# A change to a kernel

A Trainium2 kernel in Tile for eight cores. Each change is traced through the code before it is run; then its result is given, and at the end why.

## The inputs

From the reference program:

~~~python
D_MODEL = 1024
BATCH = 1
SEQ = 256
DEPTH = 2
N_A_LAYERS = DEPTH // 2
N_B_LAYERS = DEPTH - N_A_LAYERS
HEAD_DIM = 64
N_HEADS = D_MODEL // HEAD_DIM
DECAY_LORA = 64
AAA_LORA = 64
GATE_LORA = 160
N_SHIFT_MIX = 6
GN_EPS = 64e-5
RMS_EPS = 1e-6
SB_BLOCK = 128
N_GROUPS = 4
EXPERTS_PER_GROUP = 4
N_EXPERTS = N_GROUPS * EXPERTS_PER_GROUP
TOP_K_INNER = 2
D_EXPERT = 256
kernel_name = "yoco_rwkv7_stickbreak_hmoe"
_drawn_inputs = setup_float32
def setup_float32(seed: int = 0) -> dict:
    key = jax.random.key(0)
    ks = iter(jax.random.split(key, 48))
    C, H, N = D_MODEL, N_HEADS, HEAD_DIM
    nA, nB = N_A_LAYERS, N_B_LAYERS
    G, E, NE, F = N_GROUPS, EXPERTS_PER_GROUP, N_EXPERTS, D_EXPERT
    def nrm(shape, scale):
        return jax.random.normal(next(ks), shape, jnp.float32) * scale
    def unif(shape, lo, hi):
        return jax.random.uniform(next(ks), shape, jnp.float32, lo, hi)
    return {
        "x": nrm((BATCH, SEQ, C), 1.0),
        "norm_mix": 1.0 + nrm((DEPTH, C), 0.02),
        "norm_ffn": 1.0 + nrm((DEPTH, C), 0.02),
        "norm_kv": 1.0 + nrm((C,), 0.02),
        "norm_final": 1.0 + nrm((C,), 0.02),
        "rw_mix": unif((nA, N_SHIFT_MIX, C), 0.0, 1.0),
        "rw_w_rkv": nrm((nA, 3, C, C), C ** -0.5),
        "rw_w0": unif((nA, C), -5.0, -1.0),
        "rw_w1": nrm((nA, C, DECAY_LORA), C ** -0.5),
        "rw_w2": nrm((nA, DECAY_LORA, C), 0.1 * DECAY_LORA ** -0.5),
        "rw_a0": nrm((nA, C), 0.1),
        "rw_a1": nrm((nA, C, AAA_LORA), C ** -0.5),
        "rw_a2": nrm((nA, AAA_LORA, C), 0.1 * AAA_LORA ** -0.5),
        "rw_g1": nrm((nA, C, GATE_LORA), C ** -0.5),
        "rw_g2": nrm((nA, GATE_LORA, C), GATE_LORA ** -0.5),
        "rw_k_k": 0.85 + nrm((nA, C), 0.05),
        "rw_k_a": 1.0 + nrm((nA, C), 0.05),
        "rw_r_k": nrm((nA, H, N), 0.1),
        "rw_lnx_w": 1.0 + nrm((nA, C), 0.02),
        "rw_lnx_b": nrm((nA, C), 0.02),
        "rw_w_out": nrm((nA, C, C), C ** -0.5),
        "w_kv": nrm((C, 2 * C), C ** -0.5),
        "sb_w_q": nrm((nB, C, C), C ** -0.5),
        "sb_w_out": nrm((nB, C, C), C ** -0.5),
        "moe_w_group": nrm((DEPTH, C, G), C ** -0.5),
        "moe_b_group": nrm((DEPTH, G), 0.01),
        "moe_w_inner": nrm((DEPTH, C, G, E), C ** -0.5),
        "moe_b_inner": nrm((DEPTH, G, E), 0.01),
        "moe_w_gate": nrm((DEPTH, NE, C, F), C ** -0.5),
        "moe_w_up": nrm((DEPTH, NE, C, F), C ** -0.5),
        "moe_w_down": nrm((DEPTH, NE, F, C), F ** -0.5),
    }
def setup_float32(seed=0):
    import zlib
    import numpy as np
    out = dict(_drawn_inputs(seed))
    spreads = {}
    factors = {'norm_kv': 3.517,
     'norm_final': 8.281,
     'rw_w1': 6.683,
     'rw_w2': 6.596,
     'rw_lnx_w': 2.965,
     'rw_lnx_b': 2.845,
     'moe_b_group': 3.046,
     'moe_b_inner': 7.629}
    for name, (base, spread) in spreads.items():
        noise = np.random.default_rng([zlib.crc32(name.encode()), seed]).standard_normal(out[name].shape)
        drawn = base * np.exp(spread * noise) if base else spread * noise
        out[name] = __import__('jax').numpy.asarray(drawn.astype(out[name].dtype))
    for name, factor in factors.items():
        out[name] = (out[name] * factor).astype(out[name].dtype)
    return out
def setup_inputs():
    return {k: jnp.asarray(v).astype(jnp.bfloat16) for k, v in setup_float32(0).items()}
~~~

## The kernel

This version passes the check below. Parts that the changes do not touch are left out, as marked.

~~~python
import math
import numpy as np
import ml_dtypes
import concourse.bass as bass
from concourse import mybir
BF = mybir.dt.bfloat16
F32 = mybir.dt.float32
U8 = mybir.dt.uint8
HF = mybir.dt.float16
AF = mybir.ActivationFunctionType
OP = mybir.AluOpType
AX = mybir.AxisListType
ET = mybir.EngineType
G8 = [list(range(8))]
ALL = ("core_a", "core_b", "hbm")
GRP = ("core_a", "core_b")
TAB_E = "exp_and_others"
TAB_L = "natural_log_exp_and_others"
def input_shard_spec():
    return {
        "rw_w_rkv": (None, None, None, ALL),
        "rw_w0": (None, ALL),
# ... lines 23 to 38 left out
def kernel(tc, ins, outs):
# ... lines 40 to 43 left out
    with tc.sbuf_pool(name="sb", bufs=1) as sb, tc.psum_pool(name="ps", bufs=1) as psp, \
            tc.manual_schedule(engines={ET.Activation, ET.PE, ET.DVE, ET.SP}):
        rw = tc.alloc_tile_pool(name="rw", bufs=1)
        cur = [sb]
        def T(shape, name, dt=BF):
            return cur[0].tile(shape, dt, name=name)
        turn = [0]
        def PS(dt=F32, k=None):
            if k is None:
                k = turn[0] % 8
                turn[0] += 1
            return psp.tile([128, 512 if dt == F32 else 1024], dt, name="bank%d" % k, tag="bank%d" % k)
        act.preload_act_table_set(TAB_L)
        P = np.arange(128)[:, None]
# ... lines 58 to 60 left out
        LV = (1, 2, 4, 8, 16, 32, 64)
# ... lines 62 to 81 left out
        xt = rw.tile([128, 2, 1024], BF, name="xt")
# ... lines 83 to 92 left out
        w1 = rw.tile([128, 8, 64], BF, name="w1")
        a1 = rw.tile([128, 8, 64], BF, name="a1")
        g1 = rw.tile([128, 8, 160], BF, name="g1")
        wrkv = rw.tile([128, 3, 8, 128], BF, name="wrkv")
        def load_rkv(n):
            sp.dma_start(out=wrkv[:, n], in_=ins["rw_w_rkv"][0, n].rearrange("(p j) n -> p j n", j=8))
# ... lines 99 to 111 left out
        cut = T([128, 5 * 128], "cut", U8)
# ... lines 113 to 123 left out
        gffn = T([128, 2, 8], "gffn")
        sp.dma_start(out=gffn[:], in_=ins["norm_ffn"].rearrange("l (p j) -> p l j", j=8))
        wo = [T([128, 1024], "wo0"), T([128, 1024], "wo1")]
# ... lines 127 to 142 left out
        def load_moe(l, es=range(4), down=True):
            for e in es:
                sp.dma_start(out=wgate[:, l, e], in_=ins["moe_w_gate"][l, e].rearrange("(p j) f -> p j f", j=8))
                sp.dma_start(out=wup[:, l, e], in_=ins["moe_w_up"][l, e].rearrange("(p j) f -> p j f", j=8))
            if down:
                sp.dma_start(out=wdn[:, l], in_=ins["moe_w_down"][l].rearrange("e f c -> f e c"))
# ... lines 149 to 157 left out
        def C(n):
            o, w = where[n]
            return cbt[:, o:o + w]
        ident, bdh, bd64, ones1k = C("ident"), C("bdh"), C("bd64"), C("ones1k")
        ntri, mbias = C("ntri"), C("mbias")
        identh, cmat = ch[:, 0:128], ch[:, 128:256]
        m3 = cut[:, 256:640].rearrange("p (a s) -> p a s", a=3)
        mab = cut[:, 0:256].rearrange("p (a s) -> p a s", a=2)
        eps_rms, eps_gn = cf[:, 0:1], cf[:, 1:2]
# ... lines 167 to 172 left out
        identf = T([128, 128], "identf", F32)
        pool.tensor_copy(identf[:], identh)
        def v2(ap):
            return ap.rearrange("p (t s) -> p t s", t=2)
# ... lines 177 to 192 left out
        for m in LV:
# ... lines 194 to 198 left out
            else:
                pool.memset(Zs[m][:], 0.0)
        def dummy(bank, n, k=512):
            for _ in range(n):
                pe.matmul(bank[:, 0:k], lhsT=warm[:, 0:128], rhs=warm[:, 0:k], start=True, stop=True)
# ... lines 204 to 227 left out
        def tbank(j):
            b, o = place[j]
            return bt[b][:, o * 256:(o + 1) * 256]
# ... lines 231 to 247 left out
        def bmix(n, w):
            return mixv[:, n, :].unsqueeze(2).to_broadcast([128, 8, w])
# ... lines 250 to 254 left out
        for a, b in ((0, 2), (2, 4), (4, 6), (6, 8)):
            dve.tensor_tensor(xx[:, a:b, 1:256], hn[:, a:b, 0:255], hn[:, a:b, 1:256], OP.subtract)
        def mix_r(js):
            for j in js:
                act.activation(wrq[:, 0, j, :], wrkv[:, 0, j, :], AF.Copy, scale=mixf[:, 0, j:j + 1])
        mix_r(range(5))
        def mul_g(js):
            for j in js:
                act.activation(xg[:, j, :], xx[:, j, :], AF.Copy, scale=mixf[:, 5, j:j + 1])
# ... lines 264 to 270 left out
        def mm_hn(out, w):
            return [lambda j=j: pe.matmul(out, lhsT=w[:, j], rhs=hn[:, j, :], start=(j == 0), stop=False, skip_group_check=True) for j in range(8)]
        def mm_xx(out, w):
            return [lambda j=j: pe.matmul(out, lhsT=w[:, j], rhs=xx[:, j, :], start=False, stop=(j == 7), skip_group_check=True) for j in range(8)]
        def run(l, n=None):
            for _ in range(len(l) if n is None else min(n, len(l))):
                l.pop(0)()
        def flat(ap):
            return ap.rearrange("p j m c -> p j (m c)")
        pk, pwa, pr = PS(k=4), PS(k=5), PS(k=6)
        for j in range(5, 8):
            dve.tensor_scalar(wrq[:, 0, j, :], wrkv[:, 0, j, :], mixf[:, 0, j:j + 1], None, OP.mult)
        def make_xg(js):
            for j in js:
                dve.scalar_tensor_tensor(xg[:, j, :], xx[:, j, :], mixf[:, 5, j:j + 1], hn[:, j, :], OP.mult, OP.add)
# ... lines 286 to 327 left out
        tha = T([128, 256], "tha", F32)
        act.activation(tha[:], pzb[:, 0:256], AF.Tanh, bias=cvf[:, 8:9], scale=0.5)
        run(mm_xx(pr[:, 0:256], wrq[:, 0]))
        mv_ = mm_hn(pv[:, 0:256], wrkv[:, 2]) + mm_xx(pv[:, 0:256], wrq[:, 2])
        run(mv_, 1)
        bb = T([128, 256], "bb", F32)
        def half(t):
            return slice(t * 128, (t + 1) * 128)
        def norm_k(t):
            dve.tensor_tensor(kh[:, half(t)], kh[:, half(t)], prn[:, half(t)], OP.mult)
        def make_bb(t):
            dve.scalar_tensor_tensor(bb[:, half(t)], tha[:, half(t)], 1.0, kh[:, half(t)], OP.add, OP.mult)
        for t in range(2):
# ... lines 341 to 343 left out
            dve.tensor_tensor(cbias[:, t, :], cz[:, t, 64:65].to_broadcast([128, 2]), cf[:, 2:4], OP.mult)
            act.activation(E1[:, t, 0:129], cz[:, t, 0:129], AF.Exp, scale=-C0, bias=cbias[:, t, 0:1])
            act.activation(E2[:, t, 0:129], cz[:, t, 0:129], AF.Exp, scale=C0, bias=cbias[:, t, 1:2])
        norm_k(1)
        make_bb(0)
# ... lines 349 to 352 left out
        KT = T([128, 2, 128], "KT")
        AR = T([128, 2, 2, 128], "AR")
        BT = T([128, 2, 128], "BT")
# ... lines 356 to 374 left out
        def chunk_mats(t, h):
            hs = slice(64 * h, 64 * h + 64)
            b = pMr[t][h] = PS(k=(0, 4, 3, 6)[2 * t + h])
            pe.matmul(b[:, 0:128], lhsT=BT[hs, t, :], rhs=AR[hs, t, 1, :], start=True, stop=True)
            pe.matmul(b[:, 128:384], lhsT=KT[hs, t, :], rhs=AR[hs, t].rearrange("p a s -> p (a s)"), start=True, stop=True)
        def chunk_evac(t, h, half):
            p = pMr[t][h][:, 0:384].rearrange("p (a s) -> p a s", a=3)
            if half == 0:
                dve.copy_predicated(MMr[:, t, h, 1], m3[:, 1], p[:, 1])
            else:
                dve.copy_predicated(MMr[:, t, h, 0::2], m3[:, 0::2], p[:, 0::2])
        pW, pWt = [PS(k=5), PS(k=2)], [PS(k=1), PS(k=7)]
        def W_(t, h):
            return pW[t][:, h * 128:(h + 1) * 128]
        def Wt_(t, h):
            return pWt[t][:, h * 128:(h + 1) * 128]
        def ev(ap, m):
            return ap.rearrange("p h (q u c) -> p h q u c", u=2, c=m)[:, :, :, 0, :]
        def ev1(ap, m):
            return ap.rearrange("p (q u c) -> p q u c", u=2, c=m)[:, :, 0, :]
        for t in range(2):
            for h in range(2):
                pe.matmul(W_(t, h), lhsT=MMab[:, t, h, :], rhs=ident, start=(h == 0), stop=False, skip_group_check=True)
            for h in range(2):
                pe.matmul(Wt_(t, h), lhsT=ident, rhs=MMab[:, t, h, :], start=(h == 0), stop=False, skip_group_check=True)
            if t == 0:
                run(mv_, 2)
        wr = sb.tile([128, 2, 8, 20], BF, name="wr")
        pool.tensor_copy(wr[:, :, :, 0:4], wg_[:].rearrange("p l (j g) -> p l j g", g=4))
        pool.tensor_copy(wr[:, :, :, 4:20], wi_[:].rearrange("p l (j g) -> p l j g", g=16))
        Vc = T([128, 2, 128], "Vc", HF)
        ABK = T([128, 3, 128], "ABK")
        AMV = T([128, 2, 2, 128], "AMV")
# ... lines 408 to 413 left out
        h0 = sb.tile([128, 8, 32], F32, name="h0")
        WT = T([128, 2, 2, 128], "WT")
        def sig(i, step):
            np_ = (128, 32)[i]
            o = eg[0:np_, i, :]
            if step == 0:
                act.activation(o, pg[i][0:np_, 0:256], AF.Exp, scale=-1.0)
            elif step == 1:
                act.activation(o, o, AF.Ln, bias=1.0)
            else:
                act.activation((sg1, sg2)[i][:], o, AF.Exp, scale=-1.0)
        def gap(li, t):
# ... lines 426 to 454 left out
            if (li, t) == (4, 0):
                chunk_evac(0, 1, 0)
                pg[0] = PS(k=0)
                lg.extend(mm_g(pg[0][:, 0:256], 0, 128))
                run(lg, 2)
            if (li, t) == (4, 1):
# ... lines 461 to 463 left out
            if (li, t) == (5, 0):
                ptr[0] = PS(BF, k=4)
                pe.transpose(ptr[0][:, 0:128], AR[:, 1, 0, :], ident)
                pe.transpose(ptr[0][:, 128:256], BT[:, 0, :], ident)
                pe.transpose(ptr[0][:, 256:384], KT[:, 0, :], ident)
                run(lg, 2)
            if (li, t) == (5, 1):
# ... lines 471 to 475 left out
            if (li, t) == (6, 1):
# ... lines 477 to 480 left out
                pg[1] = PS(k=2)
                lg.extend(mm_g(pg[1][0:32, 0:256], 128, 160))
                run(lg, 4)
                pmv[0] = PS(k=0)
# ... lines 485 to 494 left out
        def pmv_mm(t):
            for h in range(2):
                q = 2 * t + h
                pe.matmul(pmv[0][:, q * 64:(q + 1) * 64], lhsT=MMr[:, t, h, 1, :], rhs=Vc[:, t, h * 64:h * 64 + 64], start=True, stop=True)
        def mm_g(out, a, b):
            return [lambda j=j: pe.matmul(out, lhsT=g1[:, j, a:b], rhs=xg[:, j, :], start=(j == 0), stop=(j == 7), skip_group_check=True) for j in range(8)]
        for li, m in enumerate(LV):
            nb = 64 // m
            Z = Zs[m]
            wt = MMab if m == 1 else WT
            for t in range(2):
                wv_ = ev(pW[t][:, 0:256].rearrange("p (h s) -> p h s", h=2), m)
                dve.tensor_tensor(ev(Z[:, t], m), wv_, C("lvm%d" % m).rearrange("p (q c) -> p q c", c=m).unsqueeze(1).to_broadcast([128, 2, nb, m]), OP.mult)
                for h in range(2):
                    pe.matmul(Wt_(t, h), lhsT=Z[:, t, h, :], rhs=wt[:, t, h, :], start=False, stop=False, skip_group_check=True)
                if m == 64:
                    for h in range(2):
                        pe.matmul(Wt_(t, h), lhsT=ident, rhs=ident, start=False, stop=True, skip_group_check=True)
                else:
                    for h in range(2):
                        pe.matmul(ev1(W_(t, h), m), lhsT=wt[:, t, h, :], rhs=ev(Z[:, t], m)[:, h], start=False, stop=False, skip_group_check=True)
                act.copy(WT[:, t], pWt[t][:, 0:256].rearrange("p (h s) -> p h s", h=2))
                gap(li, t)
        px, px1, pst = PS(k=5), PS(k=7), PS(k=4)
        XU = T([128, 2, 2, 128], "XU")
# ... lines 520 to 528 left out
        for h in range(2):
            hs = slice(64 * h, 64 * h + 64)
            pe.matmul(pst[hs, 0:64], lhsT=ABK[:, 2, hs], rhs=Vc[:, 0, hs], start=True, stop=False)
        for h in range(2):
            hs = slice(64 * h, 64 * h + 64)
            pe.matmul(pst[hs, 0:64], lhsT=ABK[:, 1, hs], rhs=XU[:, 0, h, 64:128], start=False, stop=True)
        for h in range(2):
            hs = slice(64 * h, 64 * h + 64)
# ... lines 537 to 542 left out
        YR = T([128, 128], "YR")
        dve.tensor_tensor(YR[:], pyr[:, 0:128], AR[:, 1, 1, :], OP.add)
        py = [PS(k=6), PS(k=5)]
        for t in range(2):
            for h in range(2):
                hs = slice(64 * h, 64 * h + 64)
                o = py[t][hs, 0:128]
                pe.matmul(o, lhsT=Vc[:, t, hs], rhs=MMr[:, t, h, 2, :], start=True, stop=False, skip_group_check=True)
                pe.matmul(o, lhsT=XU[:, t, h, 64:128], rhs=MMr[:, t, h, 0, :], start=False, stop=(t == 0), skip_group_check=True)
        pgs = PS(k=2)
        pe.matmul(pgs[:, 0:256], lhsT=g2a[:], rhs=sg1[:], start=True, stop=False)
        pe.matmul(py[1][:, 0:128], lhsT=S1[:], rhs=YR[:], start=False, stop=True, skip_group_check=True)
        wbk = PS(k=1)
        ysq = T([128, 2, 128], "ysq")
# ... lines 557 to 560 left out
        yg = sb.tile([128, 8, 32], HF, name="yg")
        sig(1, 2)
        act.activation(ysq[:, 0], py[0][:, 0:128], AF.Square)
        act.activation(ysq[:, 1], py[1][:, 0:128], AF.Square)
        pe.matmul(pgs[:, 0:256], lhsT=g2b[:], rhs=sg2[:], start=False, stop=True)
        for t in range(2):
            pe.matmul(pvr[t][:, 0:128], lhsT=bd64, rhs=ysq[:, t], start=True, stop=True)
        for t in range(2):
            act.activation(rg[:, t], pvr[t][:, 0:128], AF.Ln, bias=eps_gn)
        for t in range(2):
            act.activation(rg[:, t], rg[:, t], AF.Exp, scale=-0.5)
# ... lines 572 to 578 left out
        for t in range(2):
            dve.tensor_tensor(yg[:, 4 * t:4 * t + 4], y1[:, t].rearrange("p (s f) -> p s f", s=4),
                              qg[:, t * 128:(t + 1) * 128].rearrange("p (s f) -> p s f", s=4), OP.add)
        pxo = PS(BF, k=3)
        for j in range(8):
            pe.transpose(pxo[:, j * 32:(j + 1) * 32], xo[:].rearrange("p (q j) -> p j q", j=8)[:, j, :], ident[0:32, 0:32])
        act.copy(h0[:], pxo[:, 0:256].rearrange("p (j t) -> p j t", j=8))
        dummy(wbk, 4)
        rw.release()
        cur[0] = mp = tc.alloc_tile_pool(name="mp", bufs=1, reuse_waits="tile")
        id32 = ident[0:32, 0:32]
        class Phase:
            def __init__(self, *outs_, stream=None):
                self.cm = tc.collective(replica_groups=G8, shared_outs=[o[:] for o in outs_], sems=len(outs_))
                self.cc = self.cm.__enter__()
                self.sems = iter(self.cc.sems)
            def send(self, o, i, **kw):
                s = next(self.sems)
                self.cc.wait_inc(s, self.cc.remote_dma_broadcast_einops(o, i, remote_sem=s, **kw), acquire=[o])
            def gather(self, o, i):
                self.send(o, i, repeat="R p f -> S p R f")
            def scatter(self, o, i):
                self.send(o, i, rearrange="R p S f -> S p R f")
            def close(self):
                self.cm.__exit__(None, None, None)
        def pieces(dt):
            return (0, 4), (4, 8)
        def reduce_rows(ph, rc, partial, h, name, dt, fill, after):
            cut = pieces(dt)
            pout = [T([128, 8, hi - lo, 32], "pout%d%s" % (lo, name), dt) for lo, hi in cut]
            pd = {}
            def evac(j):
                i = int(j >= cut[1][0])
                src = pd[j][:, 0:256].rearrange("p (s t) -> p s t", s=8)
                if j % 2 == 0:
                    dve.tensor_copy(pout[i][:, :, j - cut[i][0], :], src)
                else:
                    act.copy(pout[i][:, :, j - cut[i][0], :], src)
                if j == cut[i][1] - 1:
                    ph.scatter(rc[i][:], pout[i][:].rearrange("p s j t -> p s (j t)"))
            partial(pd, evac)
            pr_ = [PS(), PS()]
            for i, (lo, hi) in enumerate(cut):
                pe.matmul(pr_[i][:, 0:32 * (hi - lo)], lhsT=identf[:], rhs=h[:, lo:hi, :].rearrange("p j t -> p (j t)"),
                          start=True, stop=False, skip_group_check=True)
            wb = PS()
            rows, rest = [], []
            for i, (lo, hi) in enumerate(cut):
                dummy(wb, fill[i])
                w = 32 * (hi - lo)
                for r in range(8):
                    pe.matmul(pr_[i][:, 0:w], lhsT=ident if dt == BF else identh, rhs=rc[i][:, r, :], start=False, stop=(r == 7), skip_group_check=True)
                rows.append(pr_[i][:, 0:w].rearrange("p (j t) -> p j t", t=32))
                rest.append(after(i, lo, hi, rows[i]))
                if dt == BF:
                    rest.pop(0)()
            for f in rest:
                f()
            dummy(wb, fill[2])
            return rows
        def stream(ph, bufs, partial, h, gains, name, dt, fill, l=None):
            rc, za, rB = bufs[0:2], bufs[2:4], bufs[4]
            cut = pieces(dt)
            hg = T([128, 8, 32], "hg" + name, HF)
            sq = T([128, 8, 32], "sq" + name)
            pB, pl = PS(), PS()
            hm = T([128, 8, 32], "hm" + name, F32)
            def after(i, lo, hi, rows):
                js = slice(lo, hi)
                if gains is not None:
                    dve.tensor_tensor(hg[:, js], rows, gains[:, js].unsqueeze(2).to_broadcast([128, hi - lo, 32]), OP.mult)
                else:
                    dve.tensor_copy(hg[:, js], rows)
                ph.gather(za[i][:].rearrange("p r j t -> p r (j t)"), hg[:, js].rearrange("p j t -> p (j t)"))
                act.activation(sq[:, js], rows, AF.Square)
                def pe_part():
                    if l is not None:
                        for j in range(lo, hi):
                            pe.matmul(pl[0:32, 0:20], lhsT=hg[:, j, :], rhs=wr[:, l, j, :], start=(j == 0), stop=(j == 7), skip_group_check=True)
                        for j in range(lo, hi):
                            pe.matmul(pl[0:32, 32:33], lhsT=sq[:, j, :], rhs=ones1k[:, 0:1], start=False, stop=(j == 7), skip_group_check=True)
                    for j in range(lo, hi):
                        pe.matmul(pB[:, 0:32], lhsT=ones1k, rhs=sq[:, j, :], start=(j == 0), stop=(j == 7), skip_group_check=True)
                return pe_part
            rows = reduce_rows(ph, rc, partial, h, name, dt, fill, after)
            rs4 = T([32, 1], "rs4" + name, F32)
            rstd = T([128, 32], "rstd" + name, F32)
            rsi = T([32, 1], "rsi" + name, F32)
            if l is not None:
                act.activation(rsi[:], pl[0:32, 32:33], AF.Ln, bias=eps_rms[0:32, :])
                act.activation(rs4[:], rsi[:], AF.Exp, scale=-0.5)
            act.activation(rstd[:], pB[:, 0:32], AF.Ln, bias=eps_rms)
            act.activation(rstd[:], rstd[:], AF.Exp, scale=-0.5)
            ph.gather(rB[:], rstd[:])
            if l == 0:
                with tc.issue_after(ph.cc.last_trigger.ins):
                    fold(wqs, wq, gmix[:, 1, :])
                    fold(wks, wk, gkv[:])
            if l is None:
                for i in range(2):
                    act.copy(hm[:, cut[i][0]:cut[i][1]], rows[i])
                return hm
            act.activation(rsi[:], rsi[:], AF.Exp, scale=0.5)
            lg = T([32, 20], "lg" + name, F32)
            dve.scalar_tensor_tensor(lg[:], pl[0:32, 0:20], rs4[:], brow[:, l, :], OP.mult, OP.add)
            gmax = T([32, 1], "gmax" + name, F32)
            dve.tensor_reduce(gmax[:], lg[:, 0:4], axis=AX.X, op=OP.max)
            off_ = T([32, 4], "off" + name, F32)
            dve.tensor_scalar(off_[:], lg[:, 0:4], gmax[:], -1e30, OP.is_lt, OP.mult)
# ... lines 688 to 693 left out
            sg = T([32, 1], "sg" + name, F32)
            act.activation(eg_[:], d[:], AF.Exp, accum_out=sg[:])
            m8 = T([32, 8], "m8" + name, F32)
            dve.max(m8[:], ilf)
            d2 = T([32, 16], "d2" + name, F32)
            dve.tensor_scalar(d2[:], ilf, m8[:, 0:1], None, OP.subtract)
            e2 = T([32, 16], "e2" + name, F32)
            act.activation(e2[:], d2[:], AF.Exp)
            dve.tensor_tensor(sg[:], sg[:], rsi[:], OP.mult)
            for i in range(2):
                act.copy(hm[:, cut[i][0]:cut[i][1]], rows[i])
            em = T([32, 16], "em" + name, F32)
            s2 = T([32, 1], "s2" + name, F32)
            dve.scalar_tensor_tensor(em[:], ilf, m8[:, 1:2], e2[:], OP.is_ge, OP.mult, accum_out=s2[:])
            den = T([32, 1], "den" + name, F32)
            dve.tensor_tensor(den[:], sg[:], s2[:], OP.mult)
            dve.reciprocal(den[:], den[:])
            diag = T([32, 16, 32], "diag" + name)
            dve.scalar_tensor_tensor(diag[:], em[:].unsqueeze(2).to_broadcast([32, 16, 32]), den[:],
                                     id32.unsqueeze(1).to_broadcast([32, 16, 32]), OP.mult, OP.mult)
            return hm, diag
        def out_proj(src, w):
            def partial(pd, evac):
                for j in range(8):
                    pd[j] = PS()
                    pe.matmul(pd[j][:, 0:256], lhsT=w[:].rearrange("p (q j) -> p j q", j=8)[:, j, :],
                              rhs=src[:].rearrange("p s t -> p (s t)"), start=True, stop=True)
                    evac(j)
            return partial
        def buffers(name, dt, gate):
            r = [T([128, 8, 32 * (hi - lo)], "rc%d%s" % (lo, name), dt) for lo, hi in pieces(dt)]
            r += [T([128, 8, hi - lo, 32], "za%d%s" % (lo, name), HF) for lo, hi in pieces(dt)]
            r += [T([128, 8, 32], "rB" + name, F32)]
            return r + ([T([128, 8, 128], "gx" + name)] if gate else [])
        def acc(za, dt):
            (_, n), _ = pieces(dt)
            return lambda j: za[int(j >= n)][:, :, j - n * int(j >= n), :]
        def toks(ap):
            return ap.rearrange("p (r t) -> p r t", r=8)
        def moe(l, ph, bufs, diag, name):
            za, rB, gx = acc(bufs[2:4], HF), bufs[4], bufs[5]
            gp, up = [], []
            def gateup(e, js, which=(0, 1)):
                for i in which:
                    w = (wgate, wup)[i]
                    for j in js:
                        pe.matmul((gp, up)[i][e][:, 0:256], lhsT=w[:, l, e, j, :], rhs=za(j), start=(j == 0), stop=(j == 7))
            def new():
                gp.append(PS())
                up.append(PS())
            hh = T([128, 4, 256], "hh" + name)
            def buf(n, dt=BF):
                return mp.tile([128, 256], dt, name=n, tag=n, bufs=4)
            gs, th, s1, ug = [None] * 4, [None] * 4, [None] * 4, [None] * 4
            def scaled(e):
                gs[e], th[e] = buf("gs", F32), buf("th", F32)
                dve.tensor_tensor(toks(gs[e][:]), toks(gp[e][:, 0:256]), rB[:], OP.mult)
            def sigm(e, i):
                if i == 0:
                    act.activation(th[e][:], gs[e][:], AF.Exp, scale=-1.0)
                elif i == 1:
                    act.activation(th[e][:], th[e][:], AF.Ln, bias=1.0)
                else:
                    act.activation(th[e][:], th[e][:], AF.Exp, scale=-1.0)
            def silu(e, eng=dve):
                s1[e] = buf("s1")
                eng.tensor_tensor(s1[e][:], th[e][:], gs[e][:], OP.mult)
            def gated(e, eng=dve):
                ug[e] = buf("ug")
                dve.tensor_tensor(toks(ug[e][:]), toks(up[e][:, 0:256]), gx[:, :, 32 * e:32 * e + 32], OP.mult)
                return eng.tensor_tensor(hh[:, e, :], s1[e][:], ug[e][:], OP.mult)
            new()
            gateup(0, range(4))
            gateup(0, range(4, 8))
            scaled(0)
            sigm(0, 0)
            new()
            gateup(1, range(8), (0,))
            gateup(1, range(4), (1,))
            pgb = PS()
            pe.matmul(pgb[:], lhsT=onesb[0:32, :], rhs=diag[:].rearrange("t g k -> t (g k)"), start=True, stop=True)
            gateup(1, range(4, 8), (1,))
            scaled(1)
            gb = T([128, 4, 2, 128], "gb" + name)
            act.copy(gb[:, :, 0, :], pgb[:].rearrange("p (g f) -> p g f", g=4))
            dve.tensor_copy(gb[:, :, 1, :], gb[:, :, 0, :])
            ph.scatter(gx[:], gb[:].rearrange("p g u f -> p (g u) f"))
            ph.close()
            sigm(0, 1)
            sigm(1, 0)
# ... lines 784 to 788 left out
            new()
            gateup(2, range(8), (0,))
            scaled(2)
            for i in range(3):
                sigm(2, i)
            new()
            gateup(3, range(8), (0,))
            gateup(2, range(8), (1,))
            gateup(3, range(8), (1,))
            if l == 0:
                dve.tensor_copy(wgate[0:1, 1, 1, 0, 0:1], gx[0:1, 0, 0:1])
                load_moe(1, (1, 2), False)
            gated(0, pool)
            scaled(3)
# ... lines 803 to 809 left out
            gated(2)
            silu(3)
            gated(3)
            def partial(pd, evac):
                def down(j, es):
                    for e in es:
                        pe.matmul(pd[j][:, 0:256], lhsT=wdn[:, l, e, :].rearrange("p (q j) -> p j q", j=8)[:, j, :],
                                  rhs=hh[:, e, :], start=(e == 0), stop=(e == 3), skip_group_check=True)
                for j in range(4):
                    pd[j] = PS()
                    down(j, (0, 1, 2))
                for j in range(4):
                    down(j, (3,))
                    evac(j)
                for j in range(4, 8):
                    pd[j] = PS()
                    down(j, (0, 1, 2, 3))
                    evac(j)
            return partial
        wqs = T([128, 8, 128], "wqs", HF)
        wks = T([128, 8, 128], "wks", HF)
        wvs = T([128, 8, 128], "wvs", HF)
        def fold(o_, w_, g_):
            return pool.tensor_tensor(o_[:], w_[:], g_.unsqueeze(2).to_broadcast([128, 8, 128]), OP.mult)
        bf = buffers("a0", HF, True)
        ph = Phase(*bf)
        h1, diag = stream(ph, bf, out_proj(yg, wo[0]), h0, gffn[:, 0, :], "a0", HF, (4, 1, 0), 0)
        part = moe(0, ph, bf, diag, "m0")
        bf = buffers("m0", BF, False)
        ph = Phase(*bf)
        h2 = stream(ph, bf, part, h1, None, "m0", BF, (0, 0, 0))
        ph.close()
        za2, rB2 = acc(bf[2:4], BF), bf[4]
        dve.tensor_copy(wgate[0:1, 1, 3, 0, 0:1], rB2[0:1, 0, 0:1])
        load_moe(1, (3,))
        qk = T([128, 2, 256], "qk", HF)
        bq, bk, pvt = PS(), PS(), PS()
        for js in (range(4), range(4, 8)):
            for b, w in ((bk, wks), (bq, wqs)):
                for j in js:
                    pe.matmul(b[:, 0:256], lhsT=w[:, j, :], rhs=za2(j), start=(j == 0), stop=(j == 7))
        dve.tensor_tensor(toks(qk[:, 1, :]), toks(bk[:, 0:256]), rB2[:], OP.mult)
        dve.scalar_tensor_tensor(toks(qk[:, 0, :]), toks(bq[:, 0:256]), 0.125, rB2[:], OP.mult, OP.mult)
        b1, b2 = [PS(), PS()], [PS(), PS()]
        for b in b1 + b2:
            pe.matmul(b[:, 0:128], lhsT=ident, rhs=mbias, start=True, stop=False, skip_group_check=True)
            pe.matmul(b[:, 256:384], lhsT=ident, rhs=mbias, start=False, stop=False, skip_group_check=True)
        def scores(b, h, last):
            hs = slice(64 * h, 64 * h + 64)
            pe.matmul(b[:, 0:256], lhsT=qk[hs, 1, 0:128], rhs=qk[hs, 0, :], start=False, stop=last, skip_group_check=True)
            pe.matmul(b[:, 256:384], lhsT=qk[hs, 1, 128:256], rhs=qk[hs, 0, 128:256], start=False, stop=last, skip_group_check=True)
        for h in range(2):
            scores(b1[h], h, True)
        for j in range(8):
            pe.matmul(pvt[:, 0:256], lhsT=wvs[:, j, :], rhs=za2(j), start=(j == 0), stop=(j == 7))
        for h in range(2):
            scores(b2[h], h, False)
        ab = T([128, 2, 384], "ab", F32)
        ex = T([128, 2, 384], "ex", F32)
# ... lines 869 to 875 left out
        for h in range(2):
            act.activation(ln[:, h], ex[:, h], AF.Ln, bias=1.0)
        vt2 = T([128, 256], "vt2", HF)
        dve.tensor_tensor(toks(vt2[:]), toks(pvt[:, 0:256]), rB2[:], OP.mult)
        pvv = PS(HF)
        V = T([128, 2, 128], "V", HF)
        po_ = PS()
        for t in range(2):
            pe.transpose(pvv[:, t * 128:(t + 1) * 128], vt2[:, t * 128:(t + 1) * 128], identh)
        dve.tensor_tensor(u[:, 0], b1[0][:, 0:384], ln[:, 0], OP.max)
        dve.tensor_tensor(u[:, 1], b1[1][:, 0:384], ln[:, 1], OP.max)
        dve.tensor_copy(V[:], v2(pvv[:, 0:256]))
        wb2 = PS()
        dummy(wb2, 4, 256)
        for h in range(2):
            pe.matmul(b2[h][:, 0:256], lhsT=ntri, rhs=u[:, h, 0:256], start=False, stop=False, skip_group_check=True)
            pe.matmul(b2[h][:, 256:384], lhsT=ntri, rhs=u[:, h, 256:384], start=False, stop=False, skip_group_check=True)
            pe.matmul(b2[h][:, 128:256], lhsT=nones[:], rhs=u[:, h, 256:384], start=False, stop=True, skip_group_check=True)
            act.activation(at[:, h], b2[h][:, 0:384], AF.Exp)
        dummy(wb2, 2, 256)
        for h in range(2):
            hs = slice(64 * h, 64 * h + 64)
            pe.matmul(po_[hs, 0:256], lhsT=V[:, 0, hs], rhs=at[:, h, 0:256], start=True, stop=False, skip_group_check=True)
            pe.matmul(po_[hs, 128:256], lhsT=V[:, 1, hs], rhs=at[:, h, 256:384], start=False, stop=True, skip_group_check=True)
        oa = T([128, 8, 32], "oa", HF)
        act.copy(oa[:], po_[:, 0:256].rearrange("p (s f) -> p s f", s=8))
        dummy(wb2, 1, 256)
        bf = buffers("a1", HF, True)
        ph = Phase(*bf)
        h3, diag = stream(ph, bf, out_proj(oa, wo[1]), h2, gffn[:, 1, :], "a1", HF, (4, 1, 0), 1)
        part = moe(1, ph, bf, diag, "m1")
        hg4 = T([128, 8, 32], "hg4", HF)
        sq4 = T([128, 8, 32], "sq4")
        pt4 = [PS(HF), PS(HF)]
        pm4 = PS()
        rcs = [T([128, 8, 32 * (hi - lo)], "rcf%d" % lo) for lo, hi in pieces(BF)]
        fa = [T([32, 8, 256], "fa%d" % i) for i in range(4)]
        ph = Phase(*rcs, *fa)
        def after(i, lo, hi, rows):
            js = slice(lo, hi)
            act.activation(sq4[:, js], rows, AF.Square)
            dve.tensor_tensor(hg4[:, js], rows, gfin[:, js].unsqueeze(2).to_broadcast([128, hi - lo, 32]), OP.mult)
            def pe_part():
                for j in range(lo, hi):
                    pe.matmul(pm4[0:32, 0:1], lhsT=sq4[:, j, :], rhs=ones1k[:, 0:1], start=(j == 0), stop=(j == 7))
                for j in range(lo, hi):
                    pe.transpose(pt4[j // 4][0:32, (j % 4) * 128:(j % 4 + 1) * 128], hg4[:, j, :], identh)
            return pe_part
        reduce_rows(ph, rcs, part, h3, "m1", BF, (0, 0, 0), after)
        rs4 = T([32, 1], "rs4", F32)
        act.activation(rs4[:], pm4[0:32, 0:1], AF.Ln, bias=eps_rms[0:32, :])
        act.activation(rs4[:], rs4[:], AF.Exp, scale=-0.5)
        fo = T([32, 128, 8], "fo")
        for i in range(4):
            qs = slice(32 * i, 32 * i + 32)
            dve.tensor_scalar(fo[:, qs, 0:4].rearrange("t q j -> t j q"), pt4[0][0:32, 0:512].rearrange("t (j q) -> t j q", j=4)[:, :, qs], rs4[:], None, OP.mult)
            act.activation(fo[:, qs, 4:8].rearrange("t q j -> t j q"), pt4[1][0:32, 0:512].rearrange("t (j q) -> t j q", j=4)[:, :, qs], AF.Copy, scale=rs4[:])
            ph.gather(fa[i][:], fo[:, qs, :].rearrange("t q j -> t (q j)"))
        ph.close()
        for i in range(4):
            sp.dma_start(out=outs[0][0].rearrange("(r p) c -> p r c", p=32)[:, :, 256 * i:256 * i + 256], in_=fa[i][:])
        mp.release()
~~~

## The check

Each version is built for the chip and then run in the instruction-level simulator with its race detector on. The run must end, and the outputs must be finite and agree with the reference within bounds. A version can fail by a data race, a semaphore race, a deadlock, NaN or inf, wrong values, a read of memory that it has not written, or a refusal by the build. The simulator fills memory that was never written with NaN and refuses most reads of bytes that still belong to an earlier tile. Tile gives a tile its slot at its first write; tiles of one tag take their slots in the order in which the code first writes them, while other ready work may be reordered; a deadlock over slots is found when the kernel is built.

## Change 1, to the kernel above

~~~diff
--- before.py
+++ after.py
@@ -602,13 +602,13 @@
             def close(self):
                 self.cm.__exit__(None, None, None)
         def pieces(dt):
-            return (0, 4), (4, 8)
-        def reduce_rows(ph, rc, partial, h, name, dt, fill, after):
+            return [(0, 4), (4, 6), (6, 8)] if dt == BF else [(0, 2), (2, 4), (4, 6), (6, 8)]
+        def reduce_rows(ph, rc, partial, h, name, dt, fill, after, banks, spare):
             cut = pieces(dt)
             pout = [T([128, 8, hi - lo, 32], "pout%d%s" % (lo, name), dt) for lo, hi in cut]
             pd = {}
             def evac(j):
-                i = int(j >= cut[1][0])
+                i = [j < hi for lo, hi in cut].index(True)
                 src = pd[j][:, 0:256].rearrange("p (s t) -> p s t", s=8)
                 if j % 2 == 0:
                     dve.tensor_copy(pout[i][:, :, j - cut[i][0], :], src)
@@ -617,32 +617,33 @@
                 if j == cut[i][1] - 1:
                     ph.scatter(rc[i][:], pout[i][:].rearrange("p s j t -> p s (j t)"))
             partial(pd, evac)
-            pr_ = [PS(), PS()]
+            own = [PS(k=b) for b in banks]
+            pr_ = []
             for i, (lo, hi) in enumerate(cut):
-                pe.matmul(pr_[i][:, 0:32 * (hi - lo)], lhsT=identf[:], rhs=h[:, lo:hi, :].rearrange("p j t -> p (j t)"),
-                          start=True, stop=False, skip_group_check=True)
-            wb = PS()
+                w = 32 * (hi - lo)
+                pr_.append(own[i % 3][:, 128 * (i // 3):128 * (i // 3) + w])
+                pe.matmul(pr_[i], lhsT=identf[:], rhs=h[:, lo:hi, :].rearrange("p j t -> p (j t)"),
+                          start=(i < 3), stop=False, skip_group_check=True)
             rows, rest = [], []
             for i, (lo, hi) in enumerate(cut):
-                dummy(wb, fill[i])
-                w = 32 * (hi - lo)
+                if fill[i]:
+                    dummy(PS(k=spare), fill[i])
                 for r in range(8):
-                    pe.matmul(pr_[i][:, 0:w], lhsT=ident if dt == BF else identh, rhs=rc[i][:, r, :], start=False, stop=(r == 7), skip_group_check=True)
-                rows.append(pr_[i][:, 0:w].rearrange("p (j t) -> p j t", t=32))
+                    pe.matmul(pr_[i], lhsT=ident if dt == BF else identh, rhs=rc[i][:, r, :], start=False, stop=(r == 7), skip_group_check=True)
+                rows.append(pr_[i].rearrange("p (j t) -> p j t", t=32))
                 rest.append(after(i, lo, hi, rows[i]))
-                if dt == BF:
+                if i > 0:
                     rest.pop(0)()
-            for f in rest:
-                f()
-            dummy(wb, fill[2])
+            rest.pop(0)()
             return rows
-        def stream(ph, bufs, partial, h, gains, name, dt, fill, l=None):
-            rc, za, rB = bufs[0:2], bufs[2:4], bufs[4]
+        def stream(ph, bufs, partial, h, gains, name, dt, fill, banks, spare, kB, l=None):
             cut = pieces(dt)
+            n = len(cut)
+            rc, za, rB = bufs[0:n], bufs[n:2 * n], bufs[2 * n]
             hg = T([128, 8, 32], "hg" + name, HF)
             sq = T([128, 8, 32], "sq" + name)
-            pB, pl = PS(), PS()
             hm = T([128, 8, 32], "hm" + name, F32)
+            pBl = []
             def after(i, lo, hi, rows):
                 js = slice(lo, hi)
                 if gains is not None:
@@ -652,22 +653,26 @@
                 ph.gather(za[i][:].rearrange("p r j t -> p r (j t)"), hg[:, js].rearrange("p j t -> p (j t)"))
                 act.activation(sq[:, js], rows, AF.Square)
                 def pe_part():
+                    if lo == 0:
+                        pBl.append(PS(k=kB))
+                    b = pBl[0]
                     if l is not None:
                         for j in range(lo, hi):
-                            pe.matmul(pl[0:32, 0:20], lhsT=hg[:, j, :], rhs=wr[:, l, j, :], start=(j == 0), stop=(j == 7), skip_group_check=True)
+                            pe.matmul(b[0:32, 0:20], lhsT=hg[:, j, :], rhs=wr[:, l, j, :], start=(j == 0), stop=(j == 7), skip_group_check=True)
                         for j in range(lo, hi):
-                            pe.matmul(pl[0:32, 32:33], lhsT=sq[:, j, :], rhs=ones1k[:, 0:1], start=False, stop=(j == 7), skip_group_check=True)
+                            pe.matmul(b[0:32, 32:33], lhsT=sq[:, j, :], rhs=ones1k[:, 0:1], start=False, stop=(j == 7), skip_group_check=True)
                     for j in range(lo, hi):
-                        pe.matmul(pB[:, 0:32], lhsT=ones1k, rhs=sq[:, j, :], start=(j == 0), stop=(j == 7), skip_group_check=True)
+                        pe.matmul(b[:, 64:96], lhsT=ones1k, rhs=sq[:, j, :], start=(j == 0 and l is None), stop=(j == 7), skip_group_check=True)
                 return pe_part
-            rows = reduce_rows(ph, rc, partial, h, name, dt, fill, after)
+            rows = reduce_rows(ph, rc, partial, h, name, dt, fill, after, banks, spare)
+            pl, pB = pBl[0], pBl[0][:, 64:96]
             rs4 = T([32, 1], "rs4" + name, F32)
             rstd = T([128, 32], "rstd" + name, F32)
             rsi = T([32, 1], "rsi" + name, F32)
             if l is not None:
                 act.activation(rsi[:], pl[0:32, 32:33], AF.Ln, bias=eps_rms[0:32, :])
                 act.activation(rs4[:], rsi[:], AF.Exp, scale=-0.5)
-            act.activation(rstd[:], pB[:, 0:32], AF.Ln, bias=eps_rms)
+            act.activation(rstd[:], pB, AF.Ln, bias=eps_rms)
             act.activation(rstd[:], rstd[:], AF.Exp, scale=-0.5)
             ph.gather(rB[:], rstd[:])
             if l == 0:
@@ -675,7 +680,7 @@
                     fold(wqs, wq, gmix[:, 1, :])
                     fold(wks, wk, gkv[:])
             if l is None:
-                for i in range(2):
+                for i in range(n):
                     act.copy(hm[:, cut[i][0]:cut[i][1]], rows[i])
                 return hm
             act.activation(rsi[:], rsi[:], AF.Exp, scale=0.5)
@@ -700,7 +705,7 @@
             e2 = T([32, 16], "e2" + name, F32)
             act.activation(e2[:], d2[:], AF.Exp)
             dve.tensor_tensor(sg[:], sg[:], rsi[:], OP.mult)
-            for i in range(2):
+            for i in range(n):
                 act.copy(hm[:, cut[i][0]:cut[i][1]], rows[i])
             em = T([32, 16], "em" + name, F32)
             s2 = T([32, 1], "s2" + name, F32)
@@ -715,7 +720,7 @@
         def out_proj(src, w):
             def partial(pd, evac):
                 for j in range(8):
-                    pd[j] = PS()
+                    pd[j] = PS(k=j)
                     pe.matmul(pd[j][:, 0:256], lhsT=w[:].rearrange("p (q j) -> p j q", j=8)[:, j, :],
                               rhs=src[:].rearrange("p s t -> p (s t)"), start=True, stop=True)
                     evac(j)
@@ -726,12 +731,15 @@
             r += [T([128, 8, 32], "rB" + name, F32)]
             return r + ([T([128, 8, 128], "gx" + name)] if gate else [])
         def acc(za, dt):
-            (_, n), _ = pieces(dt)
-            return lambda j: za[int(j >= n)][:, :, j - n * int(j >= n), :]
+            cut = pieces(dt)
+            def chunk(j):
+                i = [j < hi for lo, hi in cut].index(True)
+                return za[i][:, :, j - cut[i][0], :]
+            return chunk
         def toks(ap):
             return ap.rearrange("p (r t) -> p r t", r=8)
         def moe(l, ph, bufs, diag, name):
-            za, rB, gx = acc(bufs[2:4], HF), bufs[4], bufs[5]
+            za, rB, gx = acc(bufs[4:8], HF), bufs[8], bufs[9]
             gp, up = [], []
             def gateup(e, js, which=(0, 1)):
                 for i in which:
@@ -739,8 +747,9 @@
                     for j in js:
                         pe.matmul((gp, up)[i][e][:, 0:256], lhsT=w[:, l, e, j, :], rhs=za(j), start=(j == 0), stop=(j == 7))
             def new():
-                gp.append(PS())
-                up.append(PS())
+                e = len(gp)
+                gp.append(PS(k=(4, 6, 2, 3)[e]))
+                up.append(PS(k=(5, 7, 0, 4)[e]))
             hh = T([128, 4, 256], "hh" + name)
             def buf(n, dt=BF):
                 return mp.tile([128, 256], dt, name=n, tag=n, bufs=4)
@@ -763,14 +772,14 @@
                 dve.tensor_tensor(toks(ug[e][:]), toks(up[e][:, 0:256]), gx[:, :, 32 * e:32 * e + 32], OP.mult)
                 return eng.tensor_tensor(hh[:, e, :], s1[e][:], ug[e][:], OP.mult)
             new()
-            gateup(0, range(4))
-            gateup(0, range(4, 8))
+            for lo, hi in pieces(HF):
+                gateup(0, range(lo, hi))
             scaled(0)
             sigm(0, 0)
             new()
             gateup(1, range(8), (0,))
             gateup(1, range(4), (1,))
-            pgb = PS()
+            pgb = PS(k=1)
             pe.matmul(pgb[:], lhsT=onesb[0:32, :], rhs=diag[:].rearrange("t g k -> t (g k)"), start=True, stop=True)
             gateup(1, range(4, 8), (1,))
             scaled(1)
@@ -816,13 +825,13 @@
                         pe.matmul(pd[j][:, 0:256], lhsT=wdn[:, l, e, :].rearrange("p (q j) -> p j q", j=8)[:, j, :],
                                   rhs=hh[:, e, :], start=(e == 0), stop=(e == 3), skip_group_check=True)
                 for j in range(4):
-                    pd[j] = PS()
+                    pd[j] = PS(k=(1, 6, 2, 5)[j])
                     down(j, (0, 1, 2))
                 for j in range(4):
                     down(j, (3,))
                     evac(j)
                 for j in range(4, 8):
-                    pd[j] = PS()
+                    pd[j] = PS(k=(7, 3, 0, 4)[j - 4])
                     down(j, (0, 1, 2, 3))
                     evac(j)
             return partial
@@ -833,18 +842,19 @@
             return pool.tensor_tensor(o_[:], w_[:], g_.unsqueeze(2).to_broadcast([128, 8, 128]), OP.mult)
         bf = buffers("a0", HF, True)
         ph = Phase(*bf)
-        h1, diag = stream(ph, bf, out_proj(yg, wo[0]), h0, gffn[:, 0, :], "a0", HF, (4, 1, 0), 0)
+        h1, diag = stream(ph, bf, out_proj(yg, wo[0]), h0, gffn[:, 0, :], "a0", HF, (4, 0, 0, 0), (0, 1, 2), 4, 3, 0)
         part = moe(0, ph, bf, diag, "m0")
         bf = buffers("m0", BF, False)
         ph = Phase(*bf)
-        h2 = stream(ph, bf, part, h1, None, "m0", BF, (0, 0, 0))
+        h2 = stream(ph, bf, part, h1, None, "m0", BF, (0, 0, 0), (1, 6, 2), 4, 5)
         ph.close()
-        za2, rB2 = acc(bf[2:4], BF), bf[4]
+        za2, rB2 = acc(bf[3:6], BF), bf[6]
+        turn[0] = 3
         dve.tensor_copy(wgate[0:1, 1, 3, 0, 0:1], rB2[0:1, 0, 0:1])
         load_moe(1, (3,))
         qk = T([128, 2, 256], "qk", HF)
         bq, bk, pvt = PS(), PS(), PS()
-        for js in (range(4), range(4, 8)):
+        for js in [range(lo, hi) for lo, hi in pieces(BF)]:
             for b, w in ((bk, wks), (bq, wqs)):
                 for j in js:
                     pe.matmul(b[:, 0:256], lhsT=w[:, j, :], rhs=za2(j), start=(j == 0), stop=(j == 7))
@@ -902,12 +912,11 @@
         dummy(wb2, 1, 256)
         bf = buffers("a1", HF, True)
         ph = Phase(*bf)
-        h3, diag = stream(ph, bf, out_proj(oa, wo[1]), h2, gffn[:, 1, :], "a1", HF, (4, 1, 0), 1)
+        h3, diag = stream(ph, bf, out_proj(oa, wo[1]), h2, gffn[:, 1, :], "a1", HF, (4, 0, 0, 0), (0, 1, 2), 4, 3, 1)
         part = moe(1, ph, bf, diag, "m1")
         hg4 = T([128, 8, 32], "hg4", HF)
         sq4 = T([128, 8, 32], "sq4")
-        pt4 = [PS(HF), PS(HF)]
-        pm4 = PS()
+        pt4, pm4_ = [], []
         rcs = [T([128, 8, 32 * (hi - lo)], "rcf%d" % lo) for lo, hi in pieces(BF)]
         fa = [T([32, 8, 256], "fa%d" % i) for i in range(4)]
         ph = Phase(*rcs, *fa)
@@ -916,12 +925,17 @@
             act.activation(sq4[:, js], rows, AF.Square)
             dve.tensor_tensor(hg4[:, js], rows, gfin[:, js].unsqueeze(2).to_broadcast([128, hi - lo, 32]), OP.mult)
             def pe_part():
+                if lo == 0:
+                    pm4_.append(PS(k=5))
+                    pt4.extend([PS(HF, k=7), PS(HF, k=3)])
+                pm4 = pm4_[0]
                 for j in range(lo, hi):
                     pe.matmul(pm4[0:32, 0:1], lhsT=sq4[:, j, :], rhs=ones1k[:, 0:1], start=(j == 0), stop=(j == 7))
                 for j in range(lo, hi):
                     pe.transpose(pt4[j // 4][0:32, (j % 4) * 128:(j % 4 + 1) * 128], hg4[:, j, :], identh)
             return pe_part
-        reduce_rows(ph, rcs, part, h3, "m1", BF, (0, 0, 0), after)
+        reduce_rows(ph, rcs, part, h3, "m1", BF, (0, 0, 0), after, (1, 6, 2), 4)
+        pm4 = pm4_[0]
         rs4 = T([32, 1], "rs4", F32)
         act.activation(rs4[:], pm4[0:32, 0:1], AF.Ln, bias=eps_rms[0:32, :])
         act.activation(rs4[:], rs4[:], AF.Exp, scale=-0.5)
~~~

### Trace

1. The diff, hunk by hunk.
   - `pieces`: BF becomes (0,4),(4,6),(6,8); HF becomes four pairs.
   - `reduce_rows`: takes `banks` and `spare`; `own` holds three fixed banks; a fourth piece goes to columns 128.. of `own[0]` with `start=(i < 3)`; `wb` becomes `PS(k=spare)`; `rest` now lags by one piece.
   - `stream`: slices `bufs` by n; `pB` and `pl` merge into one bank `kB`, with columns 0:20, 32:33 and 64:96; `hm` loops run to n.
   - `out_proj`: `pd[j] = PS(k=j)`.
   - `acc`: indexes by piece.
   - `moe`: `bufs` indices 4:8, 8 and 9; fixed banks for `gp`, `up`, `pgb` and `pd`.
   - Callers: new fill, bank, spare and kB values; `turn[0] = 3`; `acc(bf[3:6])`.
   - Final phase: `pm4` and `pt4` are taken lazily in banks 5, 7 and 3.

2. Pieces and buffers. For HF, `buffers` makes rc 0..3, za 4..7, rB 8 and gx 9. `stream` has n=4 and takes `bufs[0:4]`, `bufs[4:8]`, `bufs[8]`; `moe` takes 4:8, 8, 9. For BF n=3: rc 0:3, za 3:6, rB 6, and the caller uses `bf[3:6]`, `bf[6]`. Sends in a0: 4 scatters, 4 gathers, rB and gx, ten for ten outs. In m0: 3+3+1=7. In the last phase: 3+4=7. Every `next(self.sems)` has a semaphore.

3. `evac` for HF: j=0 gives i=0, slot 0; j=1 gives slot 1 and `j == cut[0][1] - 1`, so it scatters; j=7 gives i=3, slot 1 and scatters. For BF, j=3, 5 and 7 scatter. `acc` gives HF j=5 as `za[2]` slot 1. These indices agree.

4. The lag of `rest`. HF: i=0 appends; i=1 appends and pops part 0; i=2 pops part 1; i=3 pops part 2; the trailing `rest.pop(0)()` runs part 3. BF: i=1 and i=2 pop parts 0 and 1, and the tail runs part 2. The `fill` tuples have four entries for HF and three for BF. Nothing is left unrun.

5. Does the fourth HF piece survive in bank 0? `pr_[0]` is columns 0:64 with start=True over all 128 partitions; `pr_[3]` is 128:192 with start=False. The first clears the bits of bank 0 in all four quadrants, so `pr_[3]`'s seed finds its columns clear and overwrites. Only then do the `rc` matmuls add, and no later start=True falls on that tile. TensorE writes land in issue order by the Trainium skill's PSUM page. DVE and ScalarE reads of `rows[0]` against PE writes of `pr_[3]` share a bank, and Tile's bank tracking orders them within the tensor.

6. Slots: can a bank wait in a cycle? In a0, banks 0..7 hold `pd`, all evacuated before `own` 0,1,2, the dummy on 4 and kB=3. In `moe`, `gp`/`up` use (4,5), (6,7), (2,0), (3,4): bank 4's first `gp[0]` is read by `scaled(0)` before `up[3]`; banks 2, 0 and 1 are last read by the `hm` copies inside `stream`; bank 3 by the `Ln` reads there. Down: 1 (`pgb`, copied), 6 (`gp[1]`), 2 (`gp[2]`), 5 (`up[0]`), then 7, 3, 0, 4. Their readers are written earlier than the reusing writes, as far as printed; some of `moe` is left out. After `turn[0] = 3`: bq 3, bk 4, pvt 5, b1 6 and 7, b2 0 and 1, pvv 2, po_ 3, wb2 4. `po_` follows the reads of bq. No cycle appears.

7. Last phase: `pm4` in bank 5, `pt4` in 7 and 3, with `j // 4` giving 0 for j 0..3 and 1 for j 4..7. Those banks held `pd[3]`, `pd[4]`, `pd[5]`, all evacuated. `pm4_[0]` is set by part 0 before the read after `reduce_rows`. In m0 (l None) `start=(j == 0 and l is None)` is True at j=0 over all partitions. Both are sound.

8. The merged bank for l=0 and l=1. At part 0 `b = PS(k=3)`, whose previous tenant is `pd[3]`. The writes in order:
   - `pe.matmul(b[0:32, 0:20], ... start=(j == 0)`: 32 output partitions, start at j=0.
   - `b[0:32, 32:33]`, start=False.
   - `b[:, 64:96]`, `start=(j == 0 and l is None)`, which is False at j=0 when l is 0 or 1; 128 output partitions.

   What clears the bits for columns 64:96 on partitions 32..127? The only start=True in this tile names partitions 0:32. By the Trainium skill's PSUM page, a first matmul clears the whole 2 KiB bank, but only across the 32-partition quadrants that it writes. That is quadrant 0 alone.

9. What the other quadrants hold. `pd[3][:, 0:256]` was written with start=True, stop=True over 128 partitions, setting bits for columns 0:256 in all four quadrants; `evac(3)` only reads. VectorE and ScalarE leave the bits alone. So at j=0 of part 0, `b[32:128, 64:96]` has bits set from `pd[3]` and its bytes were never written in the new tile. The matmul without start adds there: it takes in 96 × 32 words of the old output projection. Quadrant 0 overwrites and is right.

10. Does a line in between write those bytes? Between `evac(3)` and part 0, PE writes banks 4..7, `own` 0,1,2 and spare 4. None touches bank 3. No memset or zero matmul lands there. It holds on every schedule, since PE order is fixed here.

11. How it would show. The accumulation reads bytes that belong to the earlier tile `pd[3]`, and the simulator refuses such a read. If it let the add run, `rstd` would be `exp(-0.5*ln(mean square + stale))` on partitions 32..127, gathered to `rB`, which scales `gs` in `scaled(e)`: mostly finite wrong values, with NaN only where a stale word outweighs the mean square. The same happens at a1 with `pd[3]` of `out_proj(oa, wo[1])`.

12. Weighing. Indexing, semaphore counts, slot order and the shared bank 0 close. The fault is the missing start for `b[:, 64:96]` when l is given, since the clear by `b[0:32, 0:20]` reaches one quadrant in four. It is met in the first `stream`, before anything else that could fail. The forecast is a refused read of another tile's leftover PSUM bytes; second is wrong values if the accumulation is let through.

Verdict before the run: it reads memory that it has not written, or goes out of bounds (chance of passing: 14 in 100).

### Result

The version read memory that it had not written, or went out of bounds.

~~~text
concourse.bass_interp.WorkerFailure: Worker process crashed during simulation: 1 (exit code 1), 2 (exit code 1), 4 (exit code 1), 5 (exit code 1), 6 (exit code 1), 7 (exit code 1), 8 (exit code 1)
Worker 1 raised RuntimeError: Attempt to read data for psum tensor bank3_816 (id: 51) accessed memory that's potentially conflicting with
- bank3_759 (line 55, id: 42)
~~~

## Trying a fix

Steps 8 to 10 of the trace already found this fault: bank3_816 (id 51) is the merged tile `PS(k=kB)`, and bank3_759 (id 42) is the `pd[3]` before it. Some 128-partition matmul must open the merged bank, so the `b[:, 64:96]` group goes first with `start=(j == 0)`.

~~~diff
--- before.py
+++ after.py
@@ -657,11 +657,11 @@
                         pBl.append(PS(k=kB))
                     b = pBl[0]
+                    for j in range(lo, hi):
+                        pe.matmul(b[:, 64:96], lhsT=ones1k, rhs=sq[:, j, :], start=(j == 0), stop=(j == 7), skip_group_check=True)
                     if l is not None:
                         for j in range(lo, hi):
-                            pe.matmul(b[0:32, 0:20], lhsT=hg[:, j, :], rhs=wr[:, l, j, :], start=(j == 0), stop=(j == 7), skip_group_check=True)
+                            pe.matmul(b[0:32, 0:20], lhsT=hg[:, j, :], rhs=wr[:, l, j, :], start=False, stop=(j == 7), skip_group_check=True)
                         for j in range(lo, hi):
                             pe.matmul(b[0:32, 32:33], lhsT=sq[:, j, :], rhs=ones1k[:, 0:1], start=False, stop=(j == 7), skip_group_check=True)
-                    for j in range(lo, hi):
-                        pe.matmul(b[:, 64:96], lhsT=ones1k, rhs=sq[:, j, :], start=(j == 0 and l is None), stop=(j == 7), skip_group_check=True)
                 return pe_part
             rows = reduce_rows(ph, rc, partial, h, name, dt, fill, after, banks, spare)
~~~

The first matmul into the merged bank now covers 128 partitions and clears the bits of all four quadrants. Columns 0:20 and 32:33 then find clear bits at `j == 0` and overwrite; no later start falls on the tile, for `l` of 0, 1 or None. The group sizes and bank numbers stay the same. What remains is a second fault that the early stop hid; that weighs lightly. Chance of passing: 86 in 100.

The patched version passed the check.

The run bears out steps 8 to 10 and shows no second fault; the patched version was not run on a chip. The patch cures the fault and keeps the merged bank. The router matmuls on `hg` now stand behind the `b[:, 64:96]` matmuls, which need `sq`. "must open" is too strong: a zero memset of `b[:, 64:96]` before the sum would also give right values, by the Trainium skill's PSUM page.

## Why change 1 failed

The Trainium skill's PSUM page decides the case: a first matmul clears the bits of the whole 2 KiB bank, but only on the 32-partition quadrants that it writes, and a matmul without the flag adds wherever a bit is still set.

Before the change `pB` was a bank of its own, opened at j=0 by a start over all 128 partitions. `pl` was written and read on partitions 0:32 alone.

By the same page a chip would add the stale sums with no error.

The trace in hindsight. Steps 8 and 9 decided it. Recounted, the numbers hold: ten sends in a0, seven in m0, seven in the last phase; banks 3, 4, 5, 6, 7, 0, 1, 2, 3, 4 after `turn[0] = 3`, the last three if the left-out lines 869 to 875 take no bank.

This clause is false, without effect on the verdict. Step 6 says that bank 3 is last read "by the `Ln` reads there"; in `stream` the later `dve.scalar_tensor_tensor(lg[:], pl[0:32, 0:20], ...)` reads the merged tile too. That read is still written before `moe` reuses bank 3, so no cycle follows.

Step 6 rested partly on left-out lines of `moe`. The pass of the patched version settles that doubt.

To carry over. When accumulation groups are merged into one PSUM bank and only one keeps its start flag, check that this first matmul's output covers every 32-partition quadrant that the other groups write, or that their columns hold zeros there before they add.
